# A change to a kernel

A Trainium2 kernel in Tile. Each change is traced through the code before it is run; then its result is given, and at the end why.

## The inputs

From the reference program:

~~~python
D_MODEL = 1024
BATCH = 1
SEQ = 2048
DEPTH = 2
N_A_LAYERS = DEPTH // 2
N_B_LAYERS = DEPTH - N_A_LAYERS
SSM_EXPAND = 2
D_INNER = SSM_EXPAND * D_MODEL
SSM_HEAD_DIM = 64
SSM_HEADS = D_INNER // SSM_HEAD_DIM
SSM_GROUPS = 4
SSM_STATE = 128
CONV_WIDTH = 4
CHUNK = 256
CONV_DIM = D_INNER + 2 * SSM_GROUPS * SSM_STATE
SSM_IN_DIM = D_INNER + CONV_DIM + SSM_HEADS
MLA_HEADS = 16
QK_NOPE = 64
QK_ROPE = 32
V_HEAD = 64
Q_LORA = 384
KV_LORA = 256
ROPE_BASE = 10000.0
Q_BLOCK = 128
MLA_IN_DIM = Q_LORA + MLA_HEADS * V_HEAD
EPS = 1e-6
kernel_name = "yoco_mamba2_mla_hybrid"
~~~

The reference program's inputs, by name, type and shape:

~~~text
x: float32 [1, 2048, 1024]
positions: int32 [1, 2048]
g_pre: float32 [2, 1024]
ssm_w_in: float32 [1, 1024, 5152]
ssm_conv_w: float32 [1, 4, 3072]
ssm_conv_b: float32 [1, 3072]
ssm_dt_bias: float32 [1, 32]
ssm_A_log: float32 [1, 32]
ssm_D: float32 [1, 32]
ssm_g_out: float32 [1, 2048]
ssm_w_out: float32 [1, 2048, 1024]
kv_g_in: float32 [1024]
kv_w_down: float32 [1024, 288]
kv_g_latent: float32 [256]
kv_w_up: float32 [256, 2048]
mla_w_in: float32 [1, 1024, 1408]
mla_g_q: float32 [1, 384]
mla_w_uq: float32 [1, 384, 1536]
mla_w_out: float32 [1, 1024, 1024]
g_final: float32 [1024]
~~~

## The kernel

This version passes the check below. Parts that the changes do not touch are left out, as marked.

~~~python
from contextlib import ExitStack
import numpy as np
import concourse.bass as bass
import concourse.tile as tile
from concourse import mybir
from concourse._compat import with_exitstack
F32 = mybir.dt.float32
F32R = mybir.dt.float32r
BF16 = mybir.dt.bfloat16
I32 = mybir.dt.int32
AF = mybir.ActivationFunctionType
ALU = mybir.AluOpType
AX = mybir.AxisListType
PSUM = bass.MemoryType.PSUM
DRAM = bass.MemoryType.DRAM
P = 128
T = 2048
D = 1024
# ... lines 19 to 21 left out
NH = 16
EPS = 1e-6
TB = 512
NB = T // TB
KD = D // P
NEG = -1.0e30
# ... lines 28 to 33 stand in the diff
CREDIT = (
    (("VT",), ("TV",), ("VT",), ("TV",)),
    (("", "VTVT"), ("", "TTVV"), ("", "TTVV"), ("", "TTVV")),
    (("TT", "", "VVTV"), ("TV", "", "VTTV"), ("TV", "", "TTVV"), ("TTV", "", "TVV")),
    (("T", "", "", "VVTTVTV"), ("T", "V", "", "VTTVTV"), ("T", "V", "V", "TVTTV"), ("TV", "V", "", "TVTVT")),
# ... lines 39 to 48 left out
PACKED = (("ident", P), ("triu", P), ("mask", P), ("g0", KD), ("go", 16), ("cw", 96), ("cb", 24),
          ("g1", KD), ("gk", KD), ("gkl", 2), ("gqs", 3), ("inv", 1),
          ("dtb", H), ("ea", H), ("Dsk", H))
PACK = sum(n for _, n in PACKED)
C1, C2, C3 = 6.28125, 1.93500518798828125e-3, 3.01991598196e-7
class Net:
# ... lines 55 to 58 left out
    def name(self, s):
        self.n += 1
        return f"{s}_{self.n}"
    def t(self, pool, tag, shape, dt=F32, bufs=None):
        return pool.tile(shape, dt, name=self.name(tag), tag=tag, bufs=bufs)
    def mm3(self, out, l_hi, l_lo, r_hi, r_lo, start, stop):
        mm = self.nc.tensor.matmul
        mm(out, l_hi, r_hi, start=start, stop=False)
        mm(out, l_hi, r_lo, start=False, stop=False)
        mm(out, l_lo, r_hi, start=False, stop=stop)
    def split(self, hi, lo, src, scale=None):
        nc = self.nc
        if scale is None:
            nc.scalar.activation(hi, src, AF.Copy)
            nc.vector.tensor_tensor(lo, src, hi.bitcast(F32), ALU.subtract)
# ... lines 74 to 85 stand in the diff
        x = self.t(pool, "rsx", [P, 4])[:, :n]
        v.tensor_scalar(x, ms, EPS, None, ALU.add)
        b = self.t(pool, "rsb", [P, 4], I32)[:, :n]
        v.tensor_scalar(b, x.bitcast(I32), 1, None, ALU.logical_shift_right)
        y = self.t(pool, "rsy", [P, 4], bufs=6)[:, :n]
        v.tensor_scalar(y.bitcast(I32), b, -1, 0x5F3759DF, ALU.mult, ALU.add)
        for _ in range(3):
            s = self.t(pool, "rss", [P, 4])[:, :n]
            v.tensor_tensor(s, y, y, ALU.mult)
            q = self.t(pool, "rsq", [P, 4])[:, :n]
            v.scalar_tensor_tensor(q, x, -0.5, s, ALU.mult, ALU.mult)
            y2 = self.t(pool, "rsy", [P, 4], bufs=6)[:, :n]
            v.scalar_tensor_tensor(y2, q, 1.5, y, ALU.add, ALU.mult)
            y = y2
        return y
    def rows_rms(self, tiles, junk, width):
        nc = self.nc
        ms = self.t(self.sm, "ms", [P, 4])
        for i, (x, j) in enumerate(zip(tiles, junk)):
# ... lines 105 to 112 stand in the diff
    def constants(self, cp):
        nc, a = self.nc, self.a
        self.pack = cp.tile([P, PACK], F32, name="pack")
        self.idb = cp.tile([P, P], BF16, name="idb")
        self.mk = cp.tile([P, 2 * P], BF16, name="mk")
# ... lines 118 to 121 left out
    def layer_constants(self, cp):
        nc, a = self.nc, self.a
        nc.sync.dma_start(self.pack, a["c_pack"])
        wdt = self.t(self.wp, "wraw", [P, TB], bufs=WRAW)
        nc.sync.dma_start(wdt[:, :KD * H].rearrange("p (k c) -> p k c", k=KD),
# ... lines 127 to 134 left out
        self.wdt = cp.tile([P, 2, KD * H], F32R, name="wdt")
        self.split(self.wdt[:, 0, :], self.wdt[:, 1, :], wdt[:, :KD * H])
        nc.vector.tensor_scalar(self.cw, self.cw, 0.5, None, ALU.mult)
        nc.vector.tensor_scalar(self.cb, self.cb, 0.5, None, ALU.mult)
        nc.vector.tensor_scalar(self.gqs, self.gqs, 96.0 ** -0.5, None, ALU.mult)
# ... lines 140 to 142 left out
    def layers(self):
        with ExitStack() as ctx:
            tc = self.tc
            early = ExitStack()
            self.hh = early.enter_context(tc.tile_pool(name="hh", bufs=8, side="right"))
            self.wp = ctx.enter_context(tc.tile_pool(name="wp", bufs=4))
            self.sp = ctx.enter_context(tc.tile_pool(name="sp", bufs=2))
            cp = ctx.enter_context(tc.tile_pool(name="fc", bufs=1))
            self.fd = ctx.enter_context(tc.tile_pool(name="fd", bufs=2, space=DRAM))
            self.mamba(cp)
            self.mla(early)
    def mamba(self, cp):
        nc = self.nc
# ... lines 156 to 162 stand in the diff
                pass
        for n, (b, g) in enumerate(items):
            parts, total = [], 0
            if n:
                parts.append(self.outp(*items[n - 1]))
                total += 8
            if n + 1 < len(items):
# ... lines 170 to 177 stand in the diff
                total += 3
            elif g == G - 2:
# ... lines 180 to 215 stand in the diff
        outs = []
        for chans, tag, bufs in (([16 + g, 20 + g], "BC", 4), ([4 * g + j for j in range(4)], "xs", 8)):
            banks = [self.t(self.pp, "mm", [P, TB], bufs=4) for _ in chans]
            for k in range(KD):
                rows = slice(k * P, (k + 1) * P)
                if tag == "BC":
                    both = w_in[rows, DI + DI:DI + DI + 1024].rearrange("p (n q c) -> p n q c", n=2, q=G)
                    with self.tc.high_priority(AHEAD):
                        raw = self.t(self.wp, "wraw", [P, TB], bufs=WRAW)
# ... lines 225 to 236 stand in the diff
                raw = self.t(self.sp, "craw", [P, TB + 3], bufs=2)
                nc.gpsimd.tensor_copy(raw[:, 0:3], self.halo[:, ch, :])
                nc.scalar.activation(raw[:, 3:], banks[i], AF.Copy)
                nc.gpsimd.tensor_copy(self.halo[:, ch, :], raw[:, TB:TB + 3])
                acc = self.t(self.sp, "cacc", [P, TB], bufs=2)
                wk = [self.cw[:, 4 * ch + k:4 * ch + k + 1] for k in range(4)]
                nc.scalar.activation(acc, raw[:, 0:TB], AF.Identity, scale=wk[0], bias=self.cb[:, ch:ch + 1])
                for k in range(1, 4):
                    nc.vector.scalar_tensor_tensor(acc, raw[:, k:k + TB], wk[k], acc, ALU.mult, ALU.add)
                o = self.t(self.sp, tag, [P, TB], bufs=bufs)
                nc.scalar.activation(o, acc, AF.Tanh)
                nc.vector.scalar_tensor_tensor(o, o, 1.0, acc, ALU.add, ALU.mult)
                outs.append(o)
        self.conv[b, g] = outs
    def zgate(self, b, g):
        nc, xT = self.nc, self.xT[b]
        banks = [self.t(self.pp, "mm", [P, TB], bufs=4) for _ in range(4)]
        for k in range(KD):
# ... lines 255 to 261 stand in the diff
        for i in range(4):
            sz = self.t(self.sp, "sz", [P, TB], bufs=5)
            nc.scalar.activation(sz, banks[i], AF.Tanh, scale=0.5)
            nc.vector.scalar_tensor_tensor(sz, sz, 1.0, banks[i], ALU.add, ALU.mult)
            out.append(sz)
        self.sz[b, g] = out
# ... lines 268 to 274 stand in the diff
        for n in range(2):
            banks = [self.t(self.pp, "mm", [P, TB], bufs=4) for _ in range(4)]
            for j in range(4):
                r0 = g * 512 + j * P
# ... lines 279 to 285 stand in the diff
            for i in range(4):
                hv = hs[i][:, n * 512:(n + 1) * 512]
                nc.vector.scalar_tensor_tensor(hv, banks[i], rr[:, i:i + 1], hv, ALU.mult, ALU.add)
            yield
        if g == G - 1:
            for i in range(4):
                nc.sync.dma_start(self.h_d[t0 + i * P:t0 + (i + 1) * P, :], hs[i])
                if "dbg_h" in a:
                    nc.sync.dma_start(a["dbg_h"][t0 + i * P:t0 + (i + 1) * P, :], hs[i])
    def steps(self, b):
        nc, v, xT = self.nc, self.nc.vector, self.xT[b]
        ps = self.t(self.pp, "tr", [P, TB], bufs=4)
        for k in range(KD):
            h = slice(k * H, (k + 1) * H)
            self.mm3(ps[0:H, :], self.wdt[:, 0, h], self.wdt[:, 1, h], xT[k][:, 0, :], xT[k][:, 1, :],
                     k == 0, k == KD - 1)
        wk = self.t(self.sp, "big", [P, D], bufs=2)
        rt = self.t(self.sp, "yt", [H, TB], bufs=2)
        nc.scalar.activation(rt, ps[0:H, :], AF.Copy)
        ps = self.t(self.pp, "tr", [P, TB], bufs=4)
        for c in range(4):
            nc.tensor.transpose(ps[:, c * H:(c + 1) * H], rt[:, c * P:(c + 1) * P], self.ident[0:H, 0:H])
        raw, e, q, p, dA, cT = (wk[:, n * P:n * P + P] for n in range(6))
# ... lines 309 to 314 left out
        v.tensor_tensor(v4(raw), v4(ps[:, :P]), b4(self.dtb), ALU.add)
        v.scalar_tensor_tensor(e, raw, -1.0, raw, ALU.mult, ALU.max)
        nc.scalar.activation(e, e, AF.Exp, scale=-1.0)
        v.tensor_scalar(q, e, 2.0, None, ALU.add)
        v.reciprocal(q, q)
        v.tensor_tensor(e, e, q, ALU.mult)
        v.tensor_tensor(q, e, e, ALU.mult)
        v.tensor_scalar(p, q, 2.0 / 17, 2.0 / 15, ALU.mult, ALU.add)
# ... lines 323 to 329 left out
        ps = self.t(self.pp, "tr", [P, TB], bufs=4)
# ... lines 331 to 335 left out
        nc.scalar.activation(ecum, cum, AF.Exp, scale=-1.0)
        nc.scalar.activation(dec, ps[:, P:2 * P], AF.Exp, scale=-1.0)
        v.tensor_tensor(wend, ps[:, P:2 * P], cum, ALU.subtract)
        nc.scalar.activation(wend, wend, AF.Exp, scale=-1.0)
# ... lines 340 to 345 left out
    def ssd(self, b, g):
        nc, v, act = self.nc, self.nc.vector, self.nc.scalar.activation
        dt, cum, ecum, dec, wend, cumT = self.dtv[b]
        BT, CT, *xs = self.conv.pop((b, g))
        szs = self.sz.pop((b, g))
        ms = self.t(self.sm, "ms", [P, 4])
        self.yT[b, g] = []
        def v8(x):
            return x.rearrange("p (h d) -> p h d", h=8)
        for c in range(4):
            s = slice(c * P, (c + 1) * P)
# ... lines 357 to 360 left out
            last = b == NB - 1 and c == 3
            E = self.t(self.sp, "big", [P, D], bufs=2).rearrange("p (h t) -> p h t", h=8)
            nc.sync.dma_start(E.rearrange("p h t -> p (h t)"),
                              cumT[h0:h0 + 8, :].rearrange("h t -> (h t)").partition_broadcast(P))
            pb = self.t(self.pp, "tr", [P, TB], bufs=4)
# ... lines 366 to 368 left out
            act(Bt, pb[:, 0:P], AF.Copy)
            CB = self.t(self.sp, "CB", [P, P], bufs=2)
            v.tensor_tensor(CB, pb[:, P:2 * P], self.triu, ALU.mult)
            for h in range(8):
                v.tensor_scalar(E[:, h, :], E[:, h, :], cum[:, h0 + h:h0 + h + 1], 0.0, ALU.subtract, ALU.max)
            act(E, E, AF.Exp, scale=-1.0)
            v.tensor_tensor(E, E, CB.unsqueeze(1).to_broadcast([P, 8, P]), ALU.mult)
            yield
            px = self.t(self.pp, "tr", [P, TB], bufs=4)
            for j in range(4):
                nc.tensor.transpose(px[:, j * P:(j + 1) * P], xs[j][:, s], self.ident)
            X2 = self.t(self.sp, "X2", [P, 2, TB], bufs=2)
            Xd, Xw = X2[:, 0], X2[:, 1]
            v.tensor_tensor(v8(Xd), v8(px), heads(dt), ALU.mult)
            y = self.t(self.sp, "y", [P, TB], bufs=3)
            for h in range(8):
# ... lines 385 to 390 stand in the diff
                nc.tensor.matmul(yi[:, hc], E[:, h, :], Xd[:, hc], start=True, stop=True)
            v.tensor_tensor(y, y, yi, ALU.add)
            if not first:
                pi = self.t(self.pp, "tr", [P, TB], bufs=4)
                nc.tensor.matmul(pi, CT[:, s], self.state[g], start=True, stop=True)
# ... lines 396 to 401 stand in the diff
                if first:
                    st = self.state[g] = self.t(self.sp, f"st{g}", [P, TB], bufs=1)
                    v.tensor_copy(st, pst)
                else:
                    st = self.state[g]
                    v.tensor_tensor(v8(st), v8(st), heads(dec), ALU.mult)
                    v.tensor_tensor(st, st, pst, ALU.add)
            yield
            v.tensor_tensor(y, y, szs[c], ALU.mult)
            junk = self.t(self.sp, "yt", [P, TB], bufs=2)
            act(junk, y, AF.Square, scale=0.5 * 512.0 ** -0.5, accum_out=ms[:, c:c + 1])
            ps = self.t(self.pp, "tr", [P, TB], bufs=4)
            for j in range(4):
                nc.tensor.transpose(ps[:, j * P:(j + 1) * P], y[:, j * P:(j + 1) * P], self.ident)
            u = self.t(self.sp, "yT", [P, 2, 4, P], F32R, bufs=5)
            self.split(u[:, 0], u[:, 1], ps.rearrange("p (j t) -> p j t", j=4))
            self.yT[b, g].append(u)
            yield
        r = self.rsqrt(self.sm, ms, 4)
        rr = self.t(self.sm, "rr", [P, 4])
# ... lines 422 to 463 stand in the diff
        nc.sync.dma_start(pi, self.a["positions"][b * TB:(b + 1) * TB].partition_broadcast(P))
        ang = self.t(self.sp, "sz", [P, TB], bufs=5)
        v.tensor_copy(ang, pi)
        v.tensor_scalar(ang, ang, self.inv[:, 0:1], None, ALU.mult)
        k = self.t(self.sp, "yt", [P, TB], bufs=2)
        v.tensor_scalar(k, ang, 1.0 / TWO_PI, MAGIC, ALU.mult, ALU.add)
        v.tensor_scalar(k, k, MAGIC, None, ALU.subtract)
        for c in (C1, C2, C3):
            v.scalar_tensor_tensor(ang, k, -c, ang, ALU.mult, ALU.add)
        v.tensor_scalar(ang, ang, PI_LO, -PI_LO, ALU.min, ALU.max)
        cos = self.t(self.sp, "sz", [P, TB], bufs=5)
        v.scalar_tensor_tensor(cos, ang, -1.0, ang, ALU.mult, ALU.max)
        nc.scalar.activation(cos, cos, AF.Sin, scale=-1.0, bias=self.halfpi)
        nc.scalar.activation(ang, ang, AF.Sin)
        return cos, ang
    def rope(self, p1, p2, cos, sin, d1, d2, n, t0):
        nc, v = self.nc, self.nc.vector
        for pa, fa, pb, fb, op, d in ((p1, cos, p2, sin, ALU.subtract, d1), (p1, sin, p2, cos, ALU.add, d2)):
            x = self.t(self.sp, "cacc", [P, TB], bufs=2)
            y = self.t(self.sp, "craw", [P, TB], bufs=2)
            v.tensor_tensor(x[:n], pa[:n], fa[:n], ALU.mult)
            v.tensor_tensor(y[:n], pb[:n], fb[:n], ALU.mult)
            v.tensor_tensor(x[:n], x[:n], y[:n], op)
            u = self.ev()
            self.split(u[:n, 0, :], u[:n, 1, :], x[:n])
            nc.gpsimd.dma_start(d[:, :, t0:t0 + TB], u[:n].bitcast(F32))
    def token_gemm(self, xT, w, width, tag):
        banks = [self.t(self.pp, tag, [P, TB], bufs=4) for _ in range(4)]
        for k in range(KD):
            u = w(k)
# ... lines 494 to 500 stand in the diff
        raw = [self.t(self.sp, "xs", [P, TB], bufs=8) for _ in range(4)]
        for i in range(4):
            nc.scalar.activation(raw[i][:, :total], banks[i][:, :total], AF.Copy)
        nrm = [x[:, :width] for x in raw]
        r = self.rows_rms(nrm, [self.t(self.sp, "yt", [P, D], BF16, bufs=2)[:, :width] for _ in raw], width)
        for i in range(4):
            nc.vector.tensor_scalar(nrm[i], nrm[i], r[:, i:i + 1], None, ALU.mult)
        return nrm, raw
    def turned(self, nrm, gain, place):
        out = []
        for k in range(nrm[0].shape[1] // P):
            ps = self.transposed(nrm, k)
            u = place()
            self.split(u[0], u[1], ps, gain[:, k:k + 1])
            out.append(u)
        return out
    def mla_kv_down(self, b, tables):
        nc, a = self.nc, self.a
        banks = self.token_gemm(
            self.xT[NB + b],
            lambda k: self.wunit(a["kv_w_down"][k * P:(k + 1) * P, :], 288, self.gk[:, k:k + 1]), 288, "mm")
        nrm, raw = self.latent(banks, 256, 288)
        yield
        self.cT = self.turned(nrm, self.gkl,
                              lambda: [self.t(self.sp, "BC", [P, TB], F32R, bufs=4) for _ in range(2)])
        pk = []
        for j in range(2):
            ps = self.t(self.pp, "tr", [P, TB], bufs=4)
            for i in range(4):
                nc.tensor.transpose(ps[0:16, i * P:(i + 1) * P], raw[i][:, 256 + 16 * j:272 + 16 * j], self.ident)
            pk.append(ps)
        self.rope(pk[0], pk[1], *tables, self.kr_d[0:16], self.kr_d[16:32], 16, b * TB)
    def mla_cq(self, b):
        w_in = self.a["mla_w_in"]
        banks = self.token_gemm(
            self.xT[NB + b],
            lambda k: self.wunit(w_in[k * P:(k + 1) * P, 0:384], 384, self.g1[:, k:k + 1]), 384, "tr")
        nrm, _ = self.latent(banks, 384, 384)
        yield
# ... lines 540 to 554 stand in the diff
            sz = self.t(self.sp, "xs", [P, TB], bufs=8)
            nc.scalar.activation(sz, banks[i], AF.Tanh, scale=0.5)
            v.scalar_tensor_tensor(sz, sz, 1.0, banks[i], ALU.add, ALU.mult)
            r0 = n * 512 + i * P
# ... lines 559 to 605 stand in the diff
            self.tc.tile_pool(name="hp", bufs=2, side="right", reuse_waits="tile"))
        self.keys, self.vals, self.quer = {}, {}, {}
        self.load_k(0, 0, NB - 1)
    def load_vq(self):
        self.load_k(0, NB - 1, NB)
        self.load_q(0, 0)
        self.load_v(0, 0)
        self.load_q(0, 1)
        self.load_v(0, 1)
        for n in range(2, NB):
            self.load_q(0, n)
    def load_k(self, h, lo, hi):
        nc, ts = self.nc, slice(lo * TB, hi * TB)
        if lo == 0:
            self.keys[h] = self.t(self.hp, "K", [96, 2, T], F32R, bufs=2)
        nc.gpsimd.dma_start(self.keys[h][0:64, :, ts], self.kn_d[h * 64:(h + 1) * 64, :, ts])
        nc.gpsimd.dma_start(self.keys[h][64:96, :, ts], self.kr_d[:, :, ts])
    def load_v(self, h, half):
        V = self.vals[h, half] = self.t(self.xq, "xT", [P, T // P // 2, P], F32R, bufs=8)
        ts = slice(half * T // 2, (half + 1) * T // 2)
        self.nc.gpsimd.dma_start(V, self.v_d[ts, h * P:(h + 1) * P].rearrange("(k p) d -> p k d", p=P))
    def load_q(self, h, n):
        nc, ts = self.nc, slice(n * TB, (n + 1) * TB)
        Q = self.quer[h, n] = self.t(self.xq, "xT", [96, 2, TB], F32R, bufs=8)
        nc.gpsimd.dma_start(Q[0:64], self.qn_d[h * 64:(h + 1) * 64, :, ts])
        nc.gpsimd.dma_start(Q[64:80], self.q1_d[h * 16:(h + 1) * 16, :, ts])
        nc.gpsimd.dma_start(Q[80:96], self.q2_d[h * 16:(h + 1) * 16, :, ts])
    def load_wo(self, k):
        raw = self.t(self.wo, "wr", [P, 2, TB], bufs=4)
        self.nc.sync.dma_start(raw.rearrange("p n c -> p (n c)"), self.a["mla_w_out"][k * P:(k + 1) * P, :])
        self.wraw.append(raw)
    def attention(self):
        with ExitStack() as ctx:
            self.wo = self.tail.enter_context(self.tc.tile_pool(name="wo", bufs=1, side="right", reuse_waits="tile"))
            self.wraw = []
            sp = ctx.enter_context(self.tc.tile_pool(name="asp", bufs=2, reuse_waits="tile"))
            with self.tc.manual_schedule(engines={mybir.EngineType.PE}):
                self.heads(sp)
    def heads(self, sp):
        nc, v, zs = self.nc, self.nc.vector, []
        for n in range(2):
# ... lines 647 to 652 stand in the diff
            while at < kv:
                w = min(TB, kv - at)
                if kv - at == TB + P:
                    w = 384
                out.append((at, max(w, 256)))
                at += w
            return out
        def scores(h, qb, st):
            if h + 1 < NH:
                if qb == 2:
                    self.load_k(h + 1, 0, NB)
# ... lines 664 to 667 left out
            Q, K = quer.pop((h, qb)), keys[h]
            late = []
            for j in range(4):
                qs = slice(j * P, (j + 1) * P)
                parts = cuts(qb * TB + (j + 1) * P)
                nb = len(parts)
                mx = self.t(sp, "mx", [P, 4], bufs=4)
                banks = []
# ... lines 676 to 682 stand in the diff
                        if qb == j == 0:
                            nc.tensor.matmul(s[:, 0:w], self.idb, self.mk, start=False, stop=True)
                        else:
                            nc.tensor.matmul(s[:, w - P:w], self.idb, self.mk[:, 0:P], start=False, stop=True)
                    v.tensor_reduce(mx[:, n:n + 1], s[:, :w], AX.X, ALU.max)
                    banks.append((s, w))
                    yield CREDIT[qb][j][n]
# ... lines 690 to 692 left out
                sm = self.t(sp, "sm", [P, 4], bufs=4)
                st["P"].append(p)
                def exp(n, j=j, nb=nb, parts=parts, banks=banks, nm=nm, p=p, sm=sm):
                    s, w = banks[n]
                    x = self.t(sp, "Pr", [P, TB], bufs=NP)
                    nc.scalar.activation(x[:, :w], s[:, :w], AF.Exp, bias=nm, accum_out=sm[:, n:n + 1])
                    for c in range(0, w, P):
                        p[(parts[n][0] + c) // P] = x[:, c:c + P]
                    if n == nb - 1:
                        v.tensor_reduce(sums[h][:, 4 * qb + j:4 * qb + j + 1], sm[:, :nb], AX.X, ALU.add)
                late += [lambda n=n, f=exp: f(n) for n in range(nb)]
            for f in late:
                f()
        def turn(h, qb, kb, st):
            jj = max(kb - 4 * qb, 0)
            pt = self.t(self.pp, "tr", [P, TB], bufs=4)
            for j in range(jj, 4):
                nc.tensor.transpose(pt[:, j * P:(j + 1) * P], st["P"][j][kb], self.ident)
            c = slice(jj * P, TB)
            if jj == 3:
                zs.append(zs.pop(0))
                u = zs[0]
                self.split(u[:, 0, P:], u[:, 1, P:], pt[:, c])
                return u, slice(2 * P, TB)
            u = self.t(sp, "PTs", [P, 2, TB], F32R, bufs=5)
            self.split(u[:, 0, c], u[:, 1, c], pt[:, c])
# ... lines 719 to 762 left out
        step = 0
# ... lines 764 to 771 left out
    def back(self):
        nc, a, v, hp = self.nc, self.a, self.nc.vector, self.hp
        with ExitStack() as ctx:
            sp = ctx.enter_context(self.tc.tile_pool(name="bsp", bufs=2, reuse_waits="tile"))
            self.sp = sp
            W = []
            def weights(k):
# ... lines 779 to 783 left out
                hi, lo = W[k][:, :, 0], W[k][:, :, 1]
# ... lines 785 to 807 left out
            def bank(n):
                return self.t(self.pp, ("mm", "tr")[n], [P, TB], bufs=4)
# ... lines 810 to 812 left out
            def residual(h, ps, n):
                hv = h[:, n * 512:(n + 1) * 512]
                v.tensor_tensor(hv, hv, ps, ALU.add)
            def final(b, tiles, at):
                r = self.rows_rms(tiles, [self.t(sp, "junk", [P, D], BF16, bufs=2) for _ in tiles], D)
                for i, h in enumerate(tiles):
                    r0 = b * TB + (at + i) * P
                    v.scalar_tensor_tensor(h, h, r[:, i:i + 1], gf, ALU.mult, ALU.mult)
                    nc.sync.dma_start(a["out"][r0:r0 + P, :], h)
            def rows(b):
                hs = [self.t(sp, "h", [P, D], bufs=5) for _ in range(4)]
                for i in range(4):
                    r0 = b * TB + i * P
                    nc.sync.dma_start(hs[i], self.h_d[r0:r0 + P, :])
                return hs
            banks = {(n, i): bank(n) for n in range(2) for i in range(4)}
            for k in range(KD):
                weights(k)
                u = gated(0, k)
                for n in range(2):
                    for i in range(4):
                        products(banks[n, i], u, k, i, n)
                if k == 2:
                    gf = sp.tile([P, D], F32, name="gf")
                    nc.sync.dma_start(gf, a["g_final"].partition_broadcast(P))
            hs = rows(0)
            for b in range(1, NB):
                oT = []
                for n in range(2):
                    for i in range(4):
                        residual(hs[i], banks[n, i], n)
# ... lines 844 to 846 left out
                final(b - 1, hs, 0)
                oT += [gated(b, k) for k in range(6, KD)]
                hs = rows(b)
                if b < NB - 1:
                    for n in range(2):
                        for i in range(4):
                            banks[n, i] = bank(n)
# ... lines 854 to 866 stand in the diff
            cp = whole.enter_context(tc.tile_pool(name="const", bufs=1))
            dp = whole.enter_context(tc.tile_pool(name="dram", bufs=1, space=DRAM))
            self.pp = whole.enter_context(tc.tile_pool(name="pp", bufs=4, space=PSUM))
            self.sm = whole.enter_context(tc.tile_pool(name="sm", bufs=4))
            self.constants(cp)
            self.h_d = dp.tile([T, D], F32, name="h_d")
            self.gate_d = dp.tile([D, T], F32, name="gate_d")
            self.o_d = dp.tile([D, T], F32, name="o_d")
            self.ri_d = dp.tile([NH, T], F32, name="ri_d")
            self.qn_d = dp.tile([1024, 2, T], F32, name="qn_d")
            self.q1_d = dp.tile([256, 2, T], F32, name="q1_d")
            self.q2_d = dp.tile([256, 2, T], F32, name="q2_d")
            self.kn_d = dp.tile([1024, 2, T], F32, name="kn_d")
# ... lines 880 to 885 left out
            self.tail.close()
def layout(x, positions, g_pre, ssm_w_in, ssm_conv_w, ssm_conv_b, ssm_dt_bias, ssm_A_log, ssm_D,
           ssm_g_out, ssm_w_out, kv_g_in, kv_w_down, kv_g_latent, kv_w_up, mla_w_in, mla_g_q,
           mla_w_uq, mla_w_out, g_final):
# ... lines 890 to 892 left out
    up = np.asarray(kv_w_up).reshape(256, NH, 2, 64)
    uq = np.asarray(mla_w_uq)[0].reshape(384, NH, 96)
    pack = {
# ... lines 896 to 899 left out
        "g0": cols(g_pre[0]), "g1": cols(g_pre[1]), "go": cols(ssm_g_out[0]),
        "cw": np.asarray(ssm_conv_w)[0].reshape(4, 24, P).transpose(2, 1, 0).reshape(P, 96),
        "cb": cols(ssm_conv_b[0]), "gk": cols(kv_g_in), "gkl": cols(kv_g_latent), "gqs": cols(mla_g_q[0]),
# ... lines 903 to 930 left out
~~~

## The check

Each version is built for the chip and then run in the instruction-level simulator with its race detector on. The run must end, and the outputs must be finite and agree with the reference within bounds. A version can fail by a data race, a semaphore race, a deadlock, NaN or inf, wrong values, a read of memory that it has not written, or a refusal by the build. The simulator fills memory that was never written with NaN and refuses most reads of bytes that still belong to an earlier tile. Tile gives a tile its slot at its first write; tiles of one tag take their slots in the order in which the code first writes them, while other ready work may be reordered; a deadlock over slots is found when the kernel is built.

## Change 1, to the kernel above

~~~diff
--- before.py
+++ after.py
@@ -28,6 +28,7 @@
 WRAW = 3
 WSP = 6
 AHEAD = 10
+UPS = (0, 1, 2, 3, 6, 4, 5)
 NP = 24
 LAG = 20
 DEPTH = 2
@@ -74,12 +75,17 @@
         else:
             nc.scalar.activation(hi, src, AF.Copy, scale=scale)
             nc.vector.scalar_tensor_tensor(lo, src, scale, hi.bitcast(F32), ALU.mult, ALU.subtract)
-    def wunit(self, src, n, scale=None):
+    def wunit(self, src, n, scale=None, late=False):
         with self.tc.high_priority(AHEAD):
-            raw = self.t(self.wp, "wraw", [P, TB], bufs=WRAW)
+            raw = self.t(self.sp, "y", [P, TB], bufs=3) if late else self.t(self.wp, "wraw", [P, TB], bufs=WRAW)
             self.nc.sync.dma_start(raw[:, :n], src)
-            w = self.t(self.wp, "wsp", [P, 2, TB], F32R, bufs=WSP)
-            self.split(w[:, 0, :n], w[:, 1, :n], raw[:, :n], scale)
+            if late:
+                self.turn = not getattr(self, "turn", False)
+                w = [self.t(self.sp, f"st{2 * self.turn + i}", [P, TB], F32R, bufs=1) for i in range(2)]
+            else:
+                u = self.t(self.wp, "wsp", [P, 2, TB], F32R, bufs=WSP)
+                w = [u[:, i, :] for i in range(2)]
+            self.split(w[0][:, :n], w[1][:, :n], raw[:, :n], scale)
         return w
     def rsqrt(self, pool, ms, n):
         v = self.nc.vector
@@ -105,8 +111,8 @@
             nc.scalar.activation(j, x, AF.Square, scale=float(width) ** -0.5,
                                  accum_out=ms[:, i:i + 1])
         return self.rsqrt(self.sm, ms[:, :len(tiles)], len(tiles))
-    def transposed(self, tiles, k):
-        ps = self.t(self.pp, "tr", [P, TB], bufs=4)
+    def transposed(self, tiles, k, tag="tr"):
+        ps = self.t(self.pp, tag, [P, TB], bufs=4)
         for i, x in enumerate(tiles):
             self.nc.tensor.transpose(ps[:, i * P:(i + 1) * P], x[:, k * P:(k + 1) * P], self.ident)
         return ps
@@ -156,7 +162,7 @@
         self.state = [None] * G
         self.xn, self.xT, self.dtv, self.conv, self.sz, self.yT, self.rr, self.hs = {}, {}, {}, {}, {}, {}, {}, {}
         items = [(b, g) for b in range(NB) for g in range(G)]
-        self.load_x(0, self.a["x"][0:TB], 2)
+        self.load_x(0, self.a["x"][0:TB])
         self.layer_constants(cp)
         for part in (self.prep(0, self.g0), self.steps(0), self.xbc(0, 0), self.zgate(0, 0)):
             for _ in part:
@@ -170,8 +176,8 @@
                 parts += [self.xbc(*items[n + 1]), self.zgate(*items[n + 1])]
                 total += 24
             else:
-                parts += [self.mla_gate(0, 0), self.mla_gate(0, 1)]
-                total += 16
+                parts.append(self.mla_gate(0, 0))
+                total += 8
             if g == G - 2 and b + 1 < NB:
                 self.load_x(b + 1, self.a["x"][(b + 1) * TB:(b + 2) * TB])
                 parts += [self.prep(b + 1, self.g0), self.steps(b + 1)]
@@ -180,36 +186,39 @@
                 self.load_x(NB, self.h_d[0:TB])
                 parts.append(self.prep(NB))
                 total += 2
-            total = max(total, 24)
             scan, done, step = self.ssd(b, g), 0, 0
             for part in parts:
                 for _ in part:
                     step += 1
-                    while done * total < 12 * step and done < 12:
+                    while done * total < 20 * step and done < 20:
                         next(scan, None)
                         done += 1
             for _ in scan:
                 pass
         self.tail = self.outp(*items[-1])
-    def load_x(self, b, src, n=1):
+    def load_x(self, b, src, tag="hx"):
         nc = self.nc
-        self.xn[b] = xs = [self.t(self.hh, "h", [P, D], bufs=8) for _ in range(4)]
+        self.xn[b] = xs = [self.t(self.hh, tag, [P, D], bufs=4) for _ in range(4)]
         for i in range(4):
             nc.sync.dma_start(xs[i], src[i * P:(i + 1) * P, :])
-        for m in range(n):
-            part = xs[m * 4 // n:(m + 1) * 4 // n]
-            r = self.rows_rms(part, [self.t(self.sp, "yt", [P, D], BF16, bufs=2) for _ in part], D)
-            for i, x in enumerate(part):
-                nc.vector.tensor_scalar(x, x, r[:, i:i + 1], None, ALU.mult)
-    def prep(self, b, gain=None):
+        r = self.rows_rms(xs, [self.t(self.sp, "yt", [P, D], BF16, bufs=2) for _ in xs], D)
+        parts = 4 if b == 0 else 1
+        for c in range(parts):
+            for i, x in enumerate(xs):
+                v = x[:, c * D // parts:(c + 1) * D // parts]
+                if parts > 1 and i == 3:
+                    nc.scalar.activation(v, v, AF.Copy, scale=r[:, i:i + 1])
+                else:
+                    nc.vector.tensor_scalar(v, v, r[:, i:i + 1], None, ALU.mult)
+    def prep(self, b, gain=None, tag="tr", each=4):
         xs = self.xn.pop(b)
         self.xT[b] = []
         for k in range(KD):
-            ps = self.transposed(xs, k)
+            ps = self.transposed(xs, k, tag)
             u = self.t(self.xq, "xT", [P, 2, TB], F32R, bufs=8)
             self.split(u[:, 0, :], u[:, 1, :], ps, None if gain is None else gain[:, k:k + 1])
             self.xT[b].append(u)
-            if k % 4 == 3:
+            if k % each == each - 1:
                 yield
     def xbc(self, b, g):
         nc, w_in, xT = self.nc, self.a["ssm_w_in"], self.xT[b]
@@ -225,12 +234,13 @@
                         nc.sync.dma_start(raw[:, :256].rearrange("p (n c) -> p n c", n=2),
                                           both[:, :, g, :])
                         w = self.t(self.wp, "wsp", [P, 2, TB], F32R, bufs=WSP)
-                        self.split(w[:, 0, :256], w[:, 1, :256], raw[:, :256])
+                        w = [w[:, n, :256] for n in range(2)]
+                        self.split(*w, raw[:, :256])
                 else:
                     w = self.wunit(w_in[rows, DI + g * 512:DI + (g + 1) * 512], 512)
                 for i in range(len(chans)):
                     s = slice(i * P, (i + 1) * P)
-                    self.mm3(banks[i], w[:, 0, s], w[:, 1, s], xT[k][:, 0, :], xT[k][:, 1, :],
+                    self.mm3(banks[i], w[0][:, s], w[1][:, s], xT[k][:, 0, :], xT[k][:, 1, :],
                              k == 0, k == KD - 1)
                 yield
             for i, ch in enumerate(chans):
@@ -255,7 +265,7 @@
             w = self.wunit(self.a["ssm_w_in"][k * P:(k + 1) * P, g * 512:(g + 1) * 512], 512)
             for i in range(4):
                 s = slice(i * P, (i + 1) * P)
-                self.mm3(banks[i], xT[k][:, 0, s], xT[k][:, 1, s], w[:, 0, :], w[:, 1, :],
+                self.mm3(banks[i], xT[k][:, 0, s], xT[k][:, 1, s], *w,
                          k == 0, k == KD - 1)
             yield
         out = []
@@ -268,7 +278,7 @@
     def outp(self, b, g):
         nc, a, t0 = self.nc, self.a, b * TB
         if g == 0:
-            self.hs[b] = [self.t(self.hh, "h", [P, D], bufs=8) for _ in range(4)]
+            self.hs[b] = [self.t(self.hh, "hs", [P, D], bufs=4) for _ in range(4)]
             for i in range(4):
                 nc.sync.dma_start(self.hs[b][i], a["x"][t0 + i * P:t0 + (i + 1) * P, :])
         hs, yT, rr = self.hs[b], self.yT.pop((b, g)), self.rr.pop((b, g))
@@ -279,7 +289,7 @@
                 w = self.wunit(a["ssm_w_out"][r0:r0 + P, n * 512:(n + 1) * 512], 512,
                                self.go[:, 4 * g + j:4 * g + j + 1])
                 for i in range(4):
-                    self.mm3(banks[i], yT[i][:, 0, j, :], yT[i][:, 1, j, :], w[:, 0, :], w[:, 1, :],
+                    self.mm3(banks[i], yT[i][:, 0, j, :], yT[i][:, 1, j, :], *w,
                              j == 0, j == 3)
                 if j < 3:
                     yield
@@ -385,6 +395,7 @@
                 hc = slice(h * 64, (h + 1) * 64)
                 act(Xw[:, hc], px[:, hc], AF.Copy, scale=wend[:, h0 + h:h0 + h + 1])
                 act(y[:, hc], px[:, hc], AF.Copy, scale=self.Dsk[:, g * 8 + h:g * 8 + h + 1])
+            yield
             yi = self.t(self.pp, "tr", [P, TB], bufs=4)
             for h in range(8):
                 hc = slice(h * 64, (h + 1) * 64)
@@ -396,6 +407,7 @@
                 t = self.t(self.sp, "yt", [P, TB], bufs=2)
                 v.tensor_tensor(v8(t), v8(pi), heads(ecum), ALU.mult)
                 v.tensor_tensor(y, y, t, ALU.add)
+            yield
             if not last:
                 pst = self.t(self.pp, "tr", [P, TB], bufs=4)
                 nc.tensor.matmul(pst, Bt, Xw, start=True, stop=True)
@@ -422,42 +434,53 @@
         v.tensor_scalar(rr, r, 0.5, None, ALU.mult)
         self.rr[b, g] = rr
     def ev(self):
-        self.evs = (getattr(self, "evs", 0) + 1) % 3
-        tag, bufs = (("big", 2), ("yT", 5), ("X2", 2))[self.evs]
+        self.evs = self.evs[1:] + self.evs[:1]
+        tag = self.evs[0]
+        bufs = 5 if tag == "yT" else 2
         return self.t(self.sp, tag, [P, 2, TB], F32R, bufs=bufs)
     def mla(self, early):
-        def all_of(part):
-            for _ in part:
-                pass
+        def go(part, n=99):
+            for _ in range(n):
+                if next(part, self) is self:
+                    break
         for b in range(NB):
-            xT = NB + b
-            if b + 1 < NB:
-                self.load_x(xT + 1, self.h_d[(b + 1) * TB:(b + 2) * TB])
+            last = b == NB - 1
+            if not last:
+                self.load_x(NB + b + 1, self.h_d[(b + 1) * TB:(b + 2) * TB], "hs" if b == 1 else "hx")
             tables = self.rope_tables(b)
+            self.evs = ["big", "X2"] if b == 0 else ["big", "yT", "X2"]
             kv = self.mla_kv_down(b, tables)
-            next(kv)
-            if b == 0:
-                all_of(self.tail)
+            go(kv, 1)
             cq = self.mla_cq(b)
-            next(cq)
-            all_of(kv)
-            all_of(cq)
-            if b:
-                all_of(self.mla_gate(b, 0))
-            if 0 < b < NB - 1:
-                all_of(self.mla_gate(b, 1))
-            after = iter(())
-            if b + 1 < NB:
-                self.xT.pop(xT)
-                after = self.prep(xT + 1)
-            for _ in self.mla_up(b, tables):
-                next(after, None)
-            all_of(after)
+            go(cq, 1)
+            go(kv)
+            self.qT = []
+            up = self.mla_up(b, tables)
+            main = self.mla_gate(b, 0) if b else self.tail
+            for n in range(8):
+                go(main, 1)
+                go(up, 2)
+                if n == 2 and b:
+                    go(cq)
+            go(main)
+            go(cq)
+            self.evs = ["big", "yT", "X2"]
+            main = self.mla_gate(b, 1)
+            after = iter(()) if last else self.prep(NB + b + 1, None, "mm", 1)
+            for n in range(8):
+                go(main, 1)
+                go(up, 1)
+                if not last:
+                    go(after, 1)
+                elif n == 2:
+                    self.load_vq()
+            go(main)
+            go(up)
+            go(after)
+            self.xT.pop(NB + b)
             if b == NB - 2:
                 early.close()
                 self.open_heads()
-        all_of(self.mla_gate(NB - 1, 1))
-        self.load_vq()
     def rope_tables(self, b):
         nc, v = self.nc, self.nc.vector
         pi = self.t(self.sp, "yt", [P, TB], I32, bufs=2)
@@ -494,7 +517,7 @@
             for i in range(4):
                 s = slice(i * P, (i + 1) * P)
                 self.mm3(banks[i][:, :width], xT[k][:, 0, s], xT[k][:, 1, s],
-                         u[:, 0, :width], u[:, 1, :width], k == 0, k == KD - 1)
+                         u[0][:, :width], u[1][:, :width], k == 0, k == KD - 1)
         return banks
     def latent(self, banks, width, total):
         nc = self.nc
@@ -540,15 +563,15 @@
         def place():
             u = self.t(self.sp, "yT", [P, 2, TB], F32R, bufs=5)
             return u[:, 0, :], u[:, 1, :]
-        self.qT = self.turned(nrm, self.gqs, place)
+        self.qT += self.turned(nrm, self.gqs, place)
     def mla_gate(self, b, n):
         nc, v, xT, t0, c0 = self.nc, self.nc.vector, self.xT[NB + b], b * TB, 384 + n * 512
-        banks = [self.t(self.pp, "mm" if n == 0 or b == 0 else "tr", [P, TB], bufs=4) for _ in range(4)]
+        banks = [self.t(self.pp, "mm" if n == 0 else "tr", [P, TB], bufs=4) for _ in range(4)]
         for k in range(KD):
-            u = self.wunit(self.a["mla_w_in"][k * P:(k + 1) * P, c0:c0 + 512], 512, self.g1[:, k:k + 1])
+            u = self.wunit(self.a["mla_w_in"][k * P:(k + 1) * P, c0:c0 + 512], 512, self.g1[:, k:k + 1], b + n > 0)
             for i in range(4):
                 s = slice(i * P, (i + 1) * P)
-                self.mm3(banks[i], u[:, 0, s], u[:, 1, s], xT[k][:, 0, :], xT[k][:, 1, :], k == 0, k == KD - 1)
+                self.mm3(banks[i], u[0][:, s], u[1][:, s], xT[k][:, 0, :], xT[k][:, 1, :], k == 0, k == KD - 1)
             if k < KD - 1:
                 yield
         for i in range(4):
@@ -559,47 +582,50 @@
             (nc.sync if b == NB - 1 else nc.gpsimd).dma_start(self.gate_d[r0:r0 + P, t0:t0 + TB], sz)
         yield
     def mla_up(self, b, tables):
-        nc, a, cT, qT, t0 = self.nc, self.a, self.cT, self.qT, b * TB
-        def bank(tag="mm"):
+        nc, a, cT, t0 = self.nc, self.a, self.cT, b * TB
+        def bank(tag):
             return self.t(self.pp, tag, [P, TB], bufs=4)
-        def chan(xT, u, i, tag="mm"):
+        def chan(xT, u, i, tag):
             ps, s = bank(tag), slice(i * P, (i + 1) * P)
             for k, x in enumerate(xT):
-                self.mm3(ps, u[k][:, 0, s], u[k][:, 1, s], x[0], x[1], k == 0, k == len(xT) - 1)
+                self.mm3(ps, u[k][0][:, s], u[k][1][:, s], x[0], x[1], k == 0, k == len(xT) - 1)
             return ps
         def out(ps, d):
             u = self.ev()
             self.split(u[:, 0, :], u[:, 1, :], ps)
             nc.gpsimd.dma_start(d[:, :, t0:t0 + TB], u.bitcast(F32))
         def groups():
-            for n in range(4):
-                yield n, [self.wunit(a["kv_w_up"][k * P:(k + 1) * P, n * 512:(n + 1) * 512], 512) for k in range(2)]
-            for n in (2, 0, 1):
-                yield 4 + n, [self.wunit(a["mla_w_uq"][k * P:(k + 1) * P, n * 512:(n + 1) * 512], 512)
-                              for k in range(3)]
+            for n in UPS:
+                if n < 4:
+                    yield n, [self.wunit(a["kv_w_up"][k * P:(k + 1) * P, n * 512:(n + 1) * 512], 512)
+                              for k in range(2)]
+                else:
+                    c = (n - 4) * 512
+                    yield n, [self.wunit(a["mla_w_uq"][k * P:(k + 1) * P, c:c + 512], 512) for k in range(3)]
         todo = groups()
         ahead = next(todo)
         while ahead:
             (n, w), ahead = ahead, next(todo, None)
+            qT = self.qT
             for i in range(2 if n == 6 else 4):
                 r0 = n % 2 * 512 + i * P
                 if n < 2:
-                    out(chan(cT, w, i), self.kn_d[r0:r0 + P])
+                    out(chan(cT, w, i, "tr"), self.kn_d[r0:r0 + P])
                 elif n < 4:
-                    ps, s = bank(), slice(i * P, (i + 1) * P)
+                    ps, s = bank("tr"), slice(i * P, (i + 1) * P)
                     for k in range(2):
-                        self.mm3(ps, cT[k][0][:, s], cT[k][1][:, s], w[k][:, 0, :], w[k][:, 1, :], k == 0, k == 1)
+                        self.mm3(ps, cT[k][0][:, s], cT[k][1][:, s], *w[k], k == 0, k == 1)
                     u = self.ev().rearrange("p a b -> p (a b)")
                     uv = u.rearrange("p (h s d) -> p h s d", h=8, s=2)
                     self.split(uv[:, :, 0, :], uv[:, :, 1, :], ps.rearrange("p (h d) -> p h d", h=8))
                     c0 = (n - 2) * 1024
                     nc.gpsimd.dma_start(self.v_d[t0 + i * P:t0 + (i + 1) * P, c0:c0 + 1024], u.bitcast(F32))
                 elif n < 6:
-                    out(chan(qT, w, i), self.qn_d[r0:r0 + P])
+                    out(chan(qT, w, i, "mm"), self.qn_d[r0:r0 + P])
                 else:
-                    self.rope(chan(qT, w, i, "tr"), chan(qT, w, i + 2, "tr"), *tables, self.q1_d[i * P:(i + 1) * P],
+                    self.rope(chan(qT, w, i, "mm"), chan(qT, w, i + 2, "mm"), *tables, self.q1_d[i * P:(i + 1) * P],
                               self.q2_d[i * P:(i + 1) * P], P, t0)
-            yield
+                yield
     def open_heads(self):
         self.tail = ExitStack()
         self.hp = self.tail.enter_context(
@@ -647,6 +673,7 @@
             z = self.t(sp, f"z{n}", [P, 2, 2 * P], F32R, bufs=1)
             v.memset(z[:, :, 0:P].bitcast(F32), 0.0)
             zs.append(z)
+        begun = []
         keys, vals, quer = self.keys, self.vals, self.quer
         def cuts(kv):
             out, at = [], 0
@@ -676,7 +703,8 @@
                 for n, (c0, w) in enumerate(parts):
                     if late:
                         late.pop(0)()
-                    s = self.t(self.pp, "mm", [P, TB], bufs=4)
+                    begun.append(0)
+                    s = self.t(self.pp, "tr" if len(begun) <= 18 and len(begun) % 2 == 1 else "mm", [P, TB], bufs=4)
                     ks = slice(c0, c0 + w)
                     self.mm3(s[:, :w], Q[:, 0, qs], Q[:, 1, qs], K[:, 0, ks], K[:, 1, ks], True, n < nb - 1)
                     if n == nb - 1:
@@ -854,13 +882,24 @@
                         for k in range(KD):
                             for i in range(4):
                                 products(banks[n, i], oT[k], k, i, n)
-            for i in range(4):
+            for i, h in enumerate(hs):
+                ms = self.t(sp, "ms", [P, 2], bufs=2)
                 for n in range(2):
-                    ps = bank(n)
+                    ps, hv = bank(n), h[:, n * 512:(n + 1) * 512]
                     for k in range(KD):
                         products(ps, oT[k], k, i, n)
-                    residual(hs[i], ps, n)
-                final(NB - 1, hs[i:i + 1], i)
+                    residual(h, ps, n)
+                    nc.scalar.activation(self.t(sp, "junk", [P, D], BF16, bufs=2)[:, :512], hv, AF.Square,
+                                         scale=float(D) ** -0.5, accum_out=ms[:, n:n + 1])
+                    if n == 0:
+                        v.tensor_tensor(hv, hv, gf[:, :512], ALU.mult)
+                v.tensor_tensor(ms[:, 0:1], ms[:, 0:1], ms[:, 1:2], ALU.add)
+                r = self.rsqrt(self.sm, ms[:, 0:1], 1)
+                lo, hi, r0 = h[:, :512], h[:, 512:], (NB - 1) * TB + i * P
+                nc.scalar.activation(lo, lo, AF.Copy, scale=r)
+                nc.sync.dma_start(a["out"][r0:r0 + P, :512], lo)
+                v.scalar_tensor_tensor(hi, hi, r, gf[:, 512:], ALU.mult, ALU.mult)
+                nc.sync.dma_start(a["out"][r0:r0 + P, 512:], hi)
     def run(self):
         tc = self.tc
         with ExitStack() as whole:
~~~

### Trace

1. The diff in order.
   - `UPS` orders the up-projection groups 0,1,2,3,6,4,5.
   - `wunit(late=True)` takes its raw tile from tag `y` (3) and its halves from `st0..st3` (1 each). All unit callers now index a list of two.
   - `transposed` and `prep` take a PSUM tag and a yield spacing.
   - `load_x` scales in quarters for block 0, and tag `h` (8) becomes `hx` (4) and `hs` (4).
   - The mamba loop runs one gate half instead of two, and `ssd` has 20 steps instead of 12.
   - `ev` rotates a list; `mla` interleaves tail, gate, up and prep.
   - `load_vq` moves into the last block.
   - The first 18 score banks alternate between `tr` and `mm`.
   - The last block of `back` normalises in halves.

2. Unit indexing. `w = [u[:, i, :] for i in range(2)]` gives two [P,512] views. `xbc` builds `w[:, n, :256]` for BC and reads `w[0][:, s]`; `zgate` and `outp` pass `*w`; `token_gemm` reads `u[0][:, :width]`; `chan` reads `u[k][0][:, s]`; V uses `*w[k]`. Every printed use agrees.

3. Do the late halves overwrite live SSM state? `late` is `b + n > 0`. The gate run inside mamba is (0,0), so it is not late. The first late call is gate (0,1), traced after every `ssd`. The flag begins True, giving st2/st3, then st0/st1, alternating. The state's last reader is `nc.tensor.matmul(pi, CT[:, s], self.state[g]...)` in block 3, and Tile makes the new owner wait for it. Unit k+2 waits for unit k's matmuls, which come earlier. Tile sizes are equal: 512 words of 4 bytes. `y` is likewise free after `ssd`.

4. Scan count. `ssd` yields after E, after the `y` copies, after the `pi` part, after the state and after u: 5 x 4 = 20, matching `done < 20`. For n=0 total is 24, a middle item 32, the last 16. The trailing `for _ in scan` drains any rest. No `tr` bank crosses the new yields: px is read by Xd, Xw and y before the first, and yi and pi are consumed before the second. E and X2 hold one of two slots each.

5. Residual tiles. `hx` holds x for blocks 0..3, then h block 0 (NB), each loaded after the previous `prep`. `hs` holds `self.hs[b]`, taken at outp(b,0), after outp(b-1,3). In mla, b=0 loads into hx after prep(NB); b=1 loads into `hs`, whose hs[3] was stored when `go(main)` ended the tail in b=0; b=2 uses hx after b=0's prep. `early.close()` follows `go(after)` in b=2, so both are finished. No growth: 4 + 4 tiles.

6. wsp slots (6) in b=0, phase 1, where the tail is not late. The tail yields 8 times with 8 units. Up yields 4 per group, 16 over the phase. n=0: tail 1, g0 2, g1 2 = 5; n=1: tail, 6. n=6: g3's 2 are live, g6's 3 are taken after the tail's unit; n=7: the tail's unit is the sixth once n=6's matmuls are done. Those matmuls need no later wsp tile, so the order closes. Phase 2 holds g6 3 + g4 3 = 6, while the gate uses st tags. That fits exactly.

7. Is `yT` overcommitted? The tail owns 4 of 5. In b=0 `evs` is `["big", "X2"]` until the tail ends; `go(cq)`, which takes three `yT` tiles, comes after `go(main)`. For b>0 `go(cq)` is at n=2, leaving two slots for `ev`. These release on their output DMAs.

8. Does group 6 read `qT` before it is filled? `self.qT = []` precedes up, and `self.qT += ...` extends it in place. `qT = self.qT` is taken at each group start; group 6 begins at up step 17, in phase 2, after `go(cq)`. Prefetching only loads weights.

9. PSUM tags. Phase 1: gate (b,0) or tail holds four `mm`; up groups 0..3 and `turned` use `tr`. Phase 2: gate (b,1) holds four `tr`; up groups 6,4,5 and prep use `mm`, group 6 two at a time. cq's `tr` banks are copied out in `latent` before its yield, so kv's transposes can start. Nothing waits on itself. `xs`: cq's 4 plus the gate's 4 make 8.

10. xT slots (8). In phase 2 trip n the gate consumes xT[n], then `go(after, 1)` writes new xT[n]. Old tile n's other readers (kv, cq, gate n=0) are already traced. Trip 0, 4 and 7 each find the slot freed by that trip's gate matmul.

11. Does `load_vq` at n=2 of b=3 read data not yet produced? It follows `go(up, 1)` three times: step 17 is group 6 i=0 (q1_d/q2_d rows 0..127), step 18 i=1, step 19 group 4 i=0, `r0 = 0`, qn_d[0:128]. Head 0 needs qn_d[0:64] and q1_d/q2_d[0:16]: written. kn_d and v_d came in phase 1, kr_d in kv. The six Q/V tiles take xT slots freed by gate k=0..5; the gate's weights come on `sync` and need none of these DMAs. This order closes because group 6 comes ahead of group 4, as it already did before the change.

12. Score banks. The parts number 4 (qb 0), 8 (qb 1) and 3 per j in qb 2, so 18 ends within qb 2 at j=1. Odd counts use `tr`: numbers 13, 15 and 17 at the end. Exp 13 is popped before score 16 is traced. Each exp reads only its own j's scores, earlier on PE, and their maximum `nm`. A `turn` bank's wait therefore likely leads back only to earlier PE work. The lag lines are left out; nothing printed makes a cycle. Each bank carries one group with `start=True`.

13. Last block. The square of lo is taken before `hv` is multiplied by gf, then hi; the two sums add, and `rsqrt` adds EPS, with `float(D) ** -0.5` on each half. lo becomes h·gf·r, hi h·r·gf. Both `ms` columns are written before the add. In `load_x` block 0, `activation(..., AF.Copy, scale=r)` takes a [P,1] operand, which the Trainium skill allows for ScalarE.

14. Forecast. Every suspicion followed has a closing line. The riskiest new access is the early `load_vq`, closed by UPS and up step 19 writing qn_d[0:128] first; next is the exactly full wsp tag. The left-out lines of `heads` leave some doubt about bank order. A pass is expected.

Verdict before the run: it passes the check (chance of passing: 80 in 100).

### Result

The version passed the check.

## Why change 1 passed

A near version produced NaN or inf:

~~~text
NonfiniteError: q1_d_74 has 16384 nan elements, 100%
~~~

From that version to this one (the hunks that bear on the fault; 11 others are left out):

~~~diff
--- before.py
+++ after.py
@@ -29,5 +29,5 @@
 WSP = 6
 AHEAD = 10
-UPS = (0, 1, 2, 3, 4, 6, 5)
+UPS = (0, 1, 2, 3, 6, 4, 5)
 NP = 24
 LAG = 20
~~~

The easiest place to break is `self.load_vq()`, moved into the last block, where it runs after three single steps of `up`. `load_q(0, 3)` reads columns 1536 to 2047, which only block 3 writes. Phase 1 spends 16 steps on groups 0 to 3. With `UPS = (0, 1, 2, 3, 6, 4, 5)`, steps 17 and 18 are group 6, and step 17 writes `q1_d` and `q2_d` rows 0 to 127. Step 19 is group 4 with `i` = 0, which writes `qn_d` rows 0 to 127. Head 0 needs 16, 16 and 64 of those rows, so every load follows its writer in the code, and Tile can order them.

The near version has `UPS = (0, 1, 2, 3, 4, 6, 5)`. Its steps 17 to 19 are group 4 with `i` = 0, 1, 2, and group 6 starts only at step 21. The load of `q1_d` is then traced before any write of block 3's columns. One such load is 16 x 2 x 512 = 16384 elements, exactly the message's count, all NaN; that it is `load_q(0, 3)` is likely, since the message names only `q1_d_74`. The deciding rule comes from the code and the check: a load from DRAM traced before the first writer of its bytes gets never-written memory, which the simulator fills with NaN.

On a chip. No chip run of this version is shown, and a pass in the simulator leaves that open.

The trace in hindsight. The forecast was right. Step 11 decided it: it placed group 6 at up steps 17 and 18 and group 4's first slice at 19, before `load_vq`, and gave group 6 coming ahead of group 4 as the reason. The near version's message confirms that reason. Recounted, one number is incomplete: step 4 gives a middle item a total of 32, but an item with `g == G - 2` also adds 3, or 2 in the last block, for 35 or 34; this changes only the pacing of `ssd`. Step 12 counts 4, 8, 3 and 3 parts correctly, but the order of the `qb` blocks and the lag stand in left-out lines, and its claim on `turn` banks rested on them. The pass settles, for the simulator, the doubts over the exactly full `wsp` tag and the score banks.

To carry over. When a load from DRAM is moved up between interleaved generators, count the steps taken before it and check that each tensor and column range it reads, the latest block's above all, is already written by a step traced earlier.
